# A change to a kernel

A Trainium2 kernel in raw Bass. Each change is traced through the code before it is run; then its result is given, and at the end why.

## The inputs

From the reference program:

~~~python
D_MODEL = 1024
BATCH = 1
SEQ = 512
DEPTH = 2
GDN_HEADS = 8
GDN_HEAD_DIM = 128
GDN_WIDTH = GDN_HEADS * GDN_HEAD_DIM
CONV_K = 4
GDN_CHUNK = 64
DSA_HEADS = 8
DSA_HEAD_DIM = 128
DSA_WIDTH = DSA_HEADS * DSA_HEAD_DIM
IDX_HEADS = 8
IDX_HEAD_DIM = 64
TOPK_MAX = 256
DSA_QBLK = 64
ROPE_THETA = 10000.0
FF_DIM = -(-8 * D_MODEL // (3 * 256)) * 256
NORM_EPS = 1e-6
IN_SIZES = (
    3 * GDN_WIDTH,
    GDN_WIDTH,
    GDN_HEADS,
    GDN_HEADS,
    3 * DSA_WIDTH,
    IDX_HEADS * IDX_HEAD_DIM,
    IDX_HEAD_DIM,
    IDX_HEADS,
    D_MODEL,
    D_MODEL,
)
IN_COLS = 3 * GDN_WIDTH + GDN_WIDTH + 2 * GDN_HEADS + 3 * DSA_WIDTH + IDX_HEADS * IDX_HEAD_DIM + IDX_HEAD_DIM + IDX_HEADS + 2 * D_MODEL
kernel_name = "hybrid_gdn_dsa_gated_block"
_drawn_inputs = setup_inputs
def setup_inputs(seed: int = 0) -> dict:
    key = jax.random.key(seed)
    ks = jax.random.split(key, 15)
    f32 = jnp.float32
    def normal(k, shape, scale):
        return jax.random.normal(k, shape, f32) * scale
    def gain(k, shape):
        return 1.0 + 0.02 * jax.random.normal(k, shape, f32)
    x = normal(ks[0], (BATCH, SEQ, D_MODEL), 1.0)
    norm_mix = gain(ks[1], (DEPTH, D_MODEL))
    w_in = normal(ks[2], (DEPTH, D_MODEL, IN_COLS), D_MODEL ** -0.5)
    conv_w = normal(ks[3], (DEPTH, CONV_K, 3 * GDN_WIDTH), CONV_K ** -0.5)
    a_log = jnp.log(jax.random.uniform(ks[4], (DEPTH, GDN_HEADS), f32, minval=1.0, maxval=16.0))
    dt = jnp.exp(jax.random.uniform(ks[5], (DEPTH, GDN_HEADS), f32, minval=math.log(1e-3), maxval=math.log(1e-1)))
    dt_bias = dt + jnp.log(-jnp.expm1(-dt))
    gdn_norm = gain(ks[6], (DEPTH, GDN_HEAD_DIM))
    w_out_gdn = normal(ks[7], (DEPTH, GDN_WIDTH, D_MODEL), GDN_WIDTH ** -0.5)
    w_out_dsa = normal(ks[8], (DEPTH, DSA_WIDTH, D_MODEL), DSA_WIDTH ** -0.5)
    w_o = normal(ks[9], (DEPTH, D_MODEL, D_MODEL), D_MODEL ** -0.5)
    norm_ffn = gain(ks[10], (DEPTH, D_MODEL))
    w_gate_up = normal(ks[11], (DEPTH, D_MODEL, 2 * FF_DIM), D_MODEL ** -0.5)
    w_down = normal(ks[12], (DEPTH, FF_DIM, D_MODEL), FF_DIM ** -0.5)
    norm_final = gain(ks[13], (D_MODEL,))
    return {"x": x, "norm_mix": norm_mix, "w_in": w_in, "conv_w": conv_w, "a_log": a_log,
            "dt_bias": dt_bias, "gdn_norm": gdn_norm, "w_out_gdn": w_out_gdn, "w_out_dsa": w_out_dsa,
            "w_o": w_o, "norm_ffn": norm_ffn, "w_gate_up": w_gate_up, "w_down": w_down,
            "norm_final": norm_final}
def setup_inputs(seed=0):
    import zlib
    import numpy as np
    out = dict(_drawn_inputs(seed))
    spreads = {}
    factors = {'gdn_norm': 4.998, 'norm_final': 7.504, 'norm_ffn': 3.983}
    for name, (base, spread) in spreads.items():
        noise = np.random.default_rng([zlib.crc32(name.encode()), seed]).standard_normal(out[name].shape)
        drawn = base * np.exp(spread * noise) if base else spread * noise
        out[name] = __import__('jax').numpy.asarray(drawn.astype(out[name].dtype))
    for name, factor in factors.items():
        out[name] = (out[name] * factor).astype(out[name].dtype)
    return out
~~~

## The kernel

This version passes the check below. Parts that the changes do not touch are left out, as marked.

~~~python
from contextlib import ExitStack
import numpy as np
import concourse.bass as bass
from concourse import mybir
P = 128
F32 = mybir.dt.float32
F32R = mybir.dt.float32r
ALU = mybir.AluOpType
ACT = mybir.ActivationFunctionType
DEPTH, SEQ, D = 2, 512, 1024
KD = D // P
NH, HD = 8, 128
NC = SEQ // P
IH, IHD = 8, 64
TOPK = min(256, SEQ // 4)
FF = 2816
KF = FF // P
# ... lines 18 to 20 left out
FILL = -3.0e38
# ... lines 22 to 28 stand in the diff
T_WO = KD
T_UP = 2 * KF
T_DOWN = KF
T0_GDN = T_IDX
T0_DSA = T0_GDN + T_GDN
T0_MERGE = T0_DSA + T_DSA
# ... lines 35 to 41 stand in the diff
V_MIX = 0
V_FFN = V_MIX + KD
V_CONV = V_FFN + KD
# ... lines 45 to 47 left out
VECS = V_DT + NH
LEVELS = [1, 2, 4, 8, 16, 32, 64]
M_ID, M_ONE, M_INCL, M_STRICT, M_CNEG, M_LEVEL = 0, 1, 2, 3, 4, 5
MATS = M_LEVEL + len(LEVELS)
TOPK_TILES = (1, 2, 3)
ROUNDS = TOPK // 8 // PAIRS
class Steps:
    def __init__(self, sem, names):
        self.sem, self.names = sem, names
        self.start = len(names) + 1
        self.at = {n: self.start + i + 1 for i, n in enumerate(names)}
        assert len(self.at) == len(names)
        self.cursor = 0
    def after(self, turn, name):
        return turn * len(self.names) + self.at[name]
    def done(self, turns):
        return turns * len(self.names) + self.start
    def step(self, name):
        assert self.names[self.cursor % len(self.names)] == name, (name, self.names[self.cursor % len(self.names)])
        self.cursor += 1
        return self.sem
def hybrid_trunk(nc, x_t, w_tiles, vecs_in, mats_in, rope_in, out_t):
    with ExitStack() as ctx:
        sem_of = lambda name: ctx.enter_context(nc.semaphore(name))
# ... lines 72 to 84 left out
        xn_hi = sb("xn_hi", [KD, SEQ], F32R)
        squares = sb("squares", [KD, SEQ], at=place[0])
        xn_lo = sb("xn_lo", [KD, SEQ], F32R)
        w_raw = [sb(f"w_raw{i}", [KD, P]) for i in range(AHEAD)]
        w_hi = [sb(f"w_hi{i}", [KD, P], F32R) for i in range(AHEAD)]
        w_lo = [sb(f"w_lo{i}", [KD, P], F32R) for i in range(AHEAD)]
        mats = sb("mats", [MATS, P])
        rope = sb("rope", [4, SEQ])
        vecs_all = sb("vecs_all", [DEPTH * VECS + KD])
# ... lines 94 to 116 left out
        sq = sb("normalised", [KD, SEQ], at=slot(0))
# ... lines 118 to 167 left out
        sg_a = sb("sg_a", [KD, SEQ], at=sg0)
# ... lines 169 to 172 left out
        oa_lo = sb("oa_lo", [NH, SEQ], F32R, at=slot(0))
        mg_hi = sb("mg_hi", [KD, SEQ], F32R, at=sg0)
        ob_lo = sb("ob_lo", [NH, SEQ], F32R, at=ob0)
        oa_hi = sb("oa_hi", [NH, SEQ], F32R, at=rest0)
        ob_hi = sb("ob_hi", [NH, SEQ], F32R, at=rest0 + NH * KB2)
        mg_lo = sb("mg_lo", [KD, SEQ], F32R, at=rest0 + 2 * NH * KB2)
        m_a = [sb(f"m_a{j}", [SEQ], at=front0 + j * KB2) for j in range(2)]
        m_g = [sb(f"m_g{j}", [SEQ], at=front0 + (2 + j) * KB2) for j in range(2)]
# ... lines 181 to 186 left out
        bank = [ctx.enter_context(nc.psum_tensor(f"bank{b}", [P, SEQ], F32)) for b in range(8)]
        dense = bank[:2]
# ... lines 189 to 193 left out
        def over_free(col):
            return col.unsqueeze(2).to_broadcast([P, NC, P])
        def odd_blocks(x, L):
            return x[:, :, :].rearrange("p c (g two b) -> p (c g) two b", two=2, b=LEVELS[L])[:, :, 1, :]
# ... lines 198 to 203 stand in the diff
        s_hi = sem_of("w_hi_done")
        s_lo = sem_of("w_lo_done")
        s_tile = sem_of("tile_product_done")
        s_pad = sem_of("padding_set")
        s_vec = sem_of("layer_vectors_set")
        every_step = {"act": [], "dve": [], "pe": [], "pool": []}
        def steps(name, names):
            made = Steps(sem_of(name), names)
            every_step[name.rsplit("_", 1)[1]].append(made)
            return made
        ks = range(KD)
# ... lines 215 to 220 left out
        def two_of(*names):
# ... lines 222 to 229 stand in the diff
                      + ["k2", "exp_x", "exp_alog", "exp_b", "ln", "egam", "ekd", "etot"]
# ... lines 231 to 256 left out
        dsa_v = steps("dsa_dve", ["held"] + [m for t in qt4 for m in (f"m{t}", f"n{t}")] + [m for t in qt4 for m in (f"i{t}", f"p{t}")])
        dsa_a = steps("dsa_act", ["vt"] + [f"e{t}" for t in qt4] + [f"T{t}" for t in qt4] + ["o"])
# ... lines 259 to 265 stand in the diff
        dn_p = steps("down_pe", [f"m{m}" for m in range(KD - 1)])
        dn_v = steps("down_dve", [f"h{m}" for m in ks])
# ... lines 268 to 273 left out
        class Plan:
            def __init__(self, tiles):
                total = sum(FILL_WEIGHT.get(n, 1) for n in SPOTS)
                upto = [round(tiles * 3 * KD * sum(FILL_WEIGHT.get(n, 1) for n in SPOTS[:i + 1]) / total) for i in range(len(SPOTS))]
                self.products = {n: b - a for n, a, b in zip(SPOTS, [0, *upto], upto)}
                end = [next(i for i, n in enumerate(upto) if n >= 3 * KD * (m + 1)) for m in range(tiles)]
                self.ends = {n: [m for m in range(tiles) if SPOTS[end[m]] == n] for n in SPOTS}
                self.steps = {n: [] for n in SPOTS}
                if tiles == len(FR):
                    for m in CV:
                        for d, what in enumerate(("t0_", "t1_", "t2_", "tanh", "silu")):
                            self.steps[SPOTS[min(end[m] + 1 + d, end[m + 1])]].append((m, what))
        block = ctx.enter_context(nc.Block())
        @block.sync
# ... lines 288 to 297 stand in the diff
                    src = w_tiles[bass.ds(2 * i + j, 1)].rearrange("a p k m -> (a p) k m")
                    sp.dma_start(w_raw[j][:], src).then_inc(landed[j], 16)
            for k in ks:
                sp.wait_ge(fin_v.sem, fin_v.after(0, f"y{k}"))
# ... lines 302 to 304 left out
        def _(pool):
            start_counts(pool, "pool")
            def w_lo_of(tile, j):
                pool.wait_ge(s_hi, tile + 1)
                nc.gpsimd.tensor_tensor(w_lo[j][:], w_raw[j][:], w_hi[j][:].bitcast(F32), ALU.subtract).then_inc(s_lo, 1)
# ... lines 310 to 323 stand in the diff
                            pool.wait_ge(gdn_v.sem, gdn_v.after(t, f"at{s}"))
                        elif L == 2:
# ... lines 326 to 342 left out
                for L in LV:
# ... lines 344 to 354 left out
                    if L < LV[-1]:
# ... lines 356 to 362 stand in the diff
            w_lo_of(1, 1)
            with pool.Fori(0, DEPTH) as l:
                xn_lo_of(2 * l)
                plain(l, 0, T0_GDN + 8)
                with pool.Fori(0, PAIRS - 1) as i:
                    gdn(l, i, T0_GDN + 8 + 8 * i, 8)
# ... lines 369 to 375 stand in the diff
        def _(act):
# ... lines 377 to 382 left out
            def tile_done(l, n):
                act.wait_ge(s_tile, l * TILES + n + 1)
            def next_hi(l, n, j):
                w_hi_of(l * TILES + n + AHEAD, j)
# ... lines 387 to 403 left out
            def index(l):
                for j in range(5):
# ... lines 406 to 408 left out
                    copy(ix0[j % 2][:], dense[j % 2][:]).then_inc(idx_a.step(f"x{j}"), 1)
                    swap(ixs[j % 2], dense[j % 2], IHD // 2, P if j < 4 else IHD).then_inc(idx_a.step(f"xs{j}"), 1)
# ... lines 411 to 417 stand in the diff
                nc.scalar.activation(small[:, 8, :].rearrange("p (c h) -> p c h", c=NC), ab_col[:, :, NH:], ACT.Exp, scale=-1.0).then_inc(idx_a.step("exp_b"), 1)
# ... lines 419 to 422 left out
                act.wait_ge(idx_v.sem, idx_v.after(l, "togo"))
# ... lines 424 to 429 stand in the diff
                        act.wait_ge(idx_v.sem, idx_v.after(l, "acc%d_%d" % IR[u - 2]))
                    n = (t + 1) * P
                    nc.scalar.activation(irl[u % 2][:, :n], bank[2 + u % 4][:, :n], ACT.Relu).then_inc(idx_a.step(f"relu{t}_{i}"), 1)
            def front(l, i, m, during):
                ft = l * PAIRS + i
# ... lines 435 to 441 stand in the diff
                    else:
                        act.wait_ge(gdn_v.sem, gdn_v.done(l * PAIRS))
                    copy(z_raw[s][:], chunks(dense[j])).then_inc(front_a.step(f"raw{m}"), 1)
                else:
                    b = CV.index(m) % 2
                    if CV.index(m) >= 2:
                        act.wait_ge(front_v.sem, front_v.after(ft, f"silu{CV[CV.index(m) - 2]}"))
                    else:
                        act.wait_ge(front_v.sem, front_v.after(ft, "conv_w"))
                    copy(x_raw[b][:, CONV - 1:CONV - 1 + SEQ], dense[j][:]).then_inc(front_a.step(f"raw{m}"), 1)
                    tap = hconv[:, s, "qkv".index(n), CONV - 1:CONV]
                    copy(conv_acc[b][:], dense[j][:], scale=tap).then_inc(front_a.step(f"tap{m}"), 1)
            def front_tanh(l, i, m):
                ft = l * PAIRS + i
                b = CV.index(m) % 2
                act.wait_ge(front_v.sem, front_v.after(ft, f"t2_{m}"))
                nc.scalar.activation(conv_tanh[b][:], conv_acc[b][:], ACT.Tanh, scale=0.5).then_inc(front_a.step(f"tanh{m}"), 1)
# ... lines 459 to 510 left out
            def dsa_front(l, hd, m):
# ... lines 512 to 521 left out
                elif m == 2:
                    if not isinstance(hd, int):
                        act.wait_ge(dsa_p.sem, dsa_p.after(t - 1, "vt"))
                    copy(dv[:], dense[j][:]).then_inc(dsa_fa.step("xv"), 1)
# ... lines 526 to 532 stand in the diff
                copy(v_tok[:], chunks(bank[2])).then_inc(dsa_a.step("vt"), 1)
                if ahead:
                    dsa_front(l, hd + 1, 0)
                for q in qt4:
                    n = (q + 1) * P
                    act.wait_ge(dsa_v.sem, dsa_v.after(t, f"n{q}"))
                    nc.scalar.activation(s_m[q][:, :n], s_m[q][:, :n], ACT.Exp, bias=soft[:, 1, q:q + 1],
                                                   scale=HD ** -0.5, accum_out=soft[:, 2, q:q + 1]).then_inc(dsa_a.step(f"e{q}"), 1)
                if ahead:
                    dsa_front(l, hd + 1, 1)
                for q in qt4:
                    act.wait_ge(dsa_p.sem, dsa_p.after(t, f"T{q}"))
                    copy(p_t[q][:, :q + 1, :], chunks(bank[3 + q])[:, :q + 1, :]).then_inc(dsa_a.step(f"T{q}"), 1)
                    if q == 1 and ahead:
                        dsa_front(l, hd + 1, 2)
                act.wait_ge(dsa_p.sem, dsa_p.after(t, f"O{NC - 1}"))
                copy(o_b[:, bass.ds(hd, 1), :] if not isinstance(hd, int) else o_b[:, hd:hd + 1, :],
                               bank[7][:].unsqueeze(1)).then_inc(dsa_a.step("o"), 1)
                if ahead:
                    dsa_front(l, hd + 1, 3)
            def merge(l, i):
# ... lines 554 to 584 stand in the diff
                with act.Fori(0, PAIRS - 1) as i:
                    gdn(l, i, 8, lambda m: front(l, i + 1, m, True))
# ... lines 587 to 590 left out
                for w, src, dst in (("a", o_a, oa_hi), ("b", o_b, ob_hi)):
                    for k in ks:
# ... lines 593 to 598 left out
                        copy(dst[:, k, :], src[:, k, :]).then_inc(split_a.step(f"{w}{k}"), 1)
                with act.Fori(0, KD // 2) as i:
# ... lines 601 to 609 stand in the diff
                    for j in range(2):
                        n = T0_UP + 4 * i + 2 * j
# ... lines 612 to 628 stand in the diff
            start_counts(dve, "dve")
            V = nc.vector
            def tt_(out, a, b, op):
                return V.tensor_tensor(out, a, b, op)
# ... lines 633 to 639 left out
            def stats(turn):
# ... lines 641 to 645 left out
                tt_(chunks(rms_diag), ident.unsqueeze(1).to_broadcast([P, NC, P]),
                    over_free(rms_col[:, 2, :]), ALU.mult).then_inc(rms_v.step("diag"), 1)
                dve.wait_ge(rms_p.sem, rms_p.after(turn, "bc"))
            def rms(turn, gain0):
# ... lines 650 to 659 stand in the diff
                tt_(xs[:rows, :], xs[:rows, :], sin[:rows], ALU.mult).then_inc(steps_.step(names[1]), 1)
                dve.wait_ge(steps_.sem, steps_.after(turn, names[1]))
                tt_(out, out, xs[:rows, :], ALU.add).then_inc(steps_.step(names[2]), 1)
            def index(l):
# ... lines 664 to 714 left out
                V.tensor_copy(cols[:, :, 3, :], bank[4][:, :32].rearrange("p (c h) -> p h c", c=NC)).then_inc(idx_v.step("gam"), 1)
# ... lines 716 to 721 stand in the diff
                    if i == 0:
                        ins = V.tensor_scalar(left[t][:], irl[u % 2][:, :n], w_col[:, t, 0:1], None, ALU.mult)
                    else:
                        ins = stt(left[t][:], irl[u % 2][:, :n], w_col[:, t, i:i + 1], left[t][:], ALU.mult, ALU.add)
# ... lines 726 to 730 left out
            def front_start(l, i):
                ft = l * PAIRS + i
                dve.wait_ge(front_a.sem, front_a.done(ft))
                dst = hconv[:].rearrange("p s n t -> p (s n t)")
                if isinstance(i, int):
                    src = vec[:, V_CONV + 24 * i:V_CONV + 24 * i + 24]
                else:
                    src = vec[:, bass.ds(V_CONV + 24 * i, 24)]
                V.tensor_copy(dst, src).then_inc(front_v.step("conv_w"), 1)
                dve.wait_ge(front_v.sem, front_v.after(ft, "conv_w"))
            def front(l, i, m, what, during):
                ft = l * PAIRS + i
                s, n = FR[m]
                b = CV.index(m) % 2
                if what == "silu":
                    dve.wait_ge(front_a.sem, front_a.after(ft, f"tanh{m}"))
                    if during:
                        dve.wait_ge(gdn_p.sem, gdn_p.after(ft - 1, f"{'vt' if n == 'v' else 'qk'}{s}"))
                        if n == "q":
                            dve.wait_ge(gdn_g.sem, gdn_g.after(ft - 1, f"qd{s}"))
                    dst = {"q": q_f, "k": k_f, "v": v_f}[n][s]
                    stt(dst[:].rearrange("p c t -> p (c t)"), conv_tanh[b][:], 1.0, conv_acc[b][:], ALU.add, ALU.mult).then_inc(front_v.step(f"silu{m}"), 1)
                    return
                k = int(what[1])
                if k == 0:
                    dve.wait_ge(front_a.sem, front_a.after(ft, f"tap{m}"))
                else:
                    dve.wait_ge(front_v.sem, front_v.after(ft, f"t{k - 1}_{m}"))
                back = CONV - 2 - k
                stt(conv_acc[b][:], x_raw[b][:, back:back + SEQ], hconv[:, s, "qkv".index(n), back:back + 1],
                    conv_acc[b][:], ALU.mult, ALU.add).then_inc(front_v.step(f"{what}{m}"), 1)
# ... lines 762 to 926 left out
            def merge(l, i):
                t = l * (KD // 2) + i
# ... lines 929 to 939 stand in the diff
                    dve.wait_ge(mrg_a.sem, mrg_a.after(t - 1, f"hi{jm}"))
                    tt_(m_m[jm][:], m_a[jm][:], m_g[jm][:], ALU.add).then_inc(mrg_v.step(f"m{jm}"), 1)
                    dve.wait_ge(mrg_v.sem, mrg_v.after(t, f"m{jm}"))
                    dve.wait_ge(mrg_a.sem, mrg_a.after(t, f"hi{jm}"))
                    tt_(mg_lo[:, m, :], m_m[jm][:].unsqueeze(1), mg_hi[:, m, :].bitcast(F32), ALU.subtract).then_inc(mrg_v.step(f"lo{jm}"), 1)
# ... lines 945 to 951 stand in the diff
                dve.wait_ge(s_vec, l + 1)
                rms(l * 2, V_MIX)
                for b in range(2):
# ... lines 955 to 964 stand in the diff
# ... lines 965 to 1003 left out
            for k in ks:
                g0 = DEPTH * VECS + k
                stt(sq[:, k, :], h[:, k, :], vecs_all[:, g0:g0 + 1], bank[3][:], ALU.mult, ALU.mult).then_inc(fin_v.step(f"y{k}"), 1)
        @block.tensor
        def _(pe):
            start_counts(pe, "pe")
# ... lines 1010 to 1038 stand in the diff
            def stats(turn):
                for tk in range(NC):
                    tokens = slice(tk * P, (tk + 1) * P)
                    if tk == 0:
                        pe.wait_ge(rms_v.sem, rms_v.after(turn, f"sum{KD - 2}"))
                        pe.wait_ge(rms_a.sem, rms_a.after(turn, f"sq{KD - 1}"))
                    mm(bank[2][:, tk:tk + 1], squares[:, 0, tokens], ones[:, 0:1], True, False)
                    last = mm(bank[2][:, tk:tk + 1], squares[:, KD - 1, tokens], ones[:, 0:1], False, True)
# ... lines 1047 to 1057 stand in the diff
                return last
            def per_chunk(dst, lhsT, rhs):
# ... lines 1060 to 1062 left out
            def index(l, d):
# ... lines 1064 to 1073 stand in the diff
                pe.wait_ge(idx_v.sem, idx_v.after(l, "g"))
                mm(bank[4][:, 0:32], mats[:, M_INCL, :], small[:, 14, :])
                mm(bank[4][:, 32:64], ones, small[:, 14, :]).then_inc(idx_p.step("cum"), 1)
# ... lines 1077 to 1082 stand in the diff
                    mm(bank[2 + u % 4][:, :n], iq[r:r + IHD, i // 2, t * P:(t + 1) * P], ik[r:r + IHD, :n]).then_inc(idx_p.step(f"lg{t}_{i}"), 1)
            def front(l, i, during):
                def bank_free(m):
                    ft = l * PAIRS + i
                    if m >= 2:
                        n = FR[m - 2][1]
                        pe.wait_ge(front_a.sem, front_a.after(ft, f"tap{m - 2}" if n != "z" else f"raw{m - 2}"))
                    elif during:
# ... lines 1091 to 1097 stand in the diff
                    if m >= 2:
                        pe.wait_ge(dsa_fa.sem, dsa_fa.after(t, f"xs{'qk'[m - 2]}"))
                    elif isinstance(hd, int):
# ... lines 1101 to 1107 stand in the diff
                d.issue(dense_after["start"])
# ... lines 1109 to 1209 left out
            def dsa(l, hd, d):
                t = l * NH + hd
                def fill(n):
                    if d:
                        d.issue(n)
# ... lines 1215 to 1218 left out
                pe.wait_ge(dsa_fv.sem, dsa_fv.after(t, "k"))
# ... lines 1220 to 1240 stand in the diff
                index(l, first_pair)
                first_pair.finish()
# ... lines 1243 to 1248 left out
                with pe.Fori(0, KD // 2) as i:
# ... lines 1250 to 1287 stand in the diff
                    mm(out, w_hi[j][:, m, :], hi, first, False)
                    mm(out, w_hi[j][:, m, :], lo, False, False)
                    return mm(out, w_lo[j][:, m, :], hi, False, last)
                def down(k, first):
                    for j in range(2):
                        pe.wait_ge(s_lo, l * TILES + T0_DOWN + k + j + 1)
# ... lines 1294 to 1315 stand in the diff
    parts = []
# ... lines 1317 to 1326 left out
def weight_tiles(w_in, w_out_gdn, w_out_dsa, w_o, w_gate_up, w_down):
    def cut(w):
        return w.reshape(KD, P, -1, P).transpose(2, 1, 0, 3)
    def padded(*parts):
        w = np.zeros((D, P), np.float32)
        w[:, :sum(p.shape[1] for p in parts)] = np.concatenate(parts, 1)
        return cut(w)
    gw = NH * HD
    tiles = []
# ... lines 1336 to 1348 stand in the diff
    j, i = np.mgrid[:P, :P]
    mats = np.zeros((MATS, P, P), np.float32)
    mats[M_ID] = i == j
    mats[M_ONE] = 1
    mats[M_INCL] = i >= j
    mats[M_STRICT] = i > j
    mats[M_CNEG] = np.where(i > j, NEG, 0)
# ... lines 1356 to 1385 left out
~~~

## The check

Each version is built for the chip and then run in the instruction-level simulator with its race detector on. The run must end, and the outputs must be finite and agree with the reference within bounds. A version can fail by a data race, a semaphore race, a deadlock, NaN or inf, wrong values, a read of memory that it has not written, or a refusal by the build. The simulator fills memory that was never written with NaN and refuses most reads of bytes that still belong to an earlier tile. The race detector takes semaphore waits and drains, with what follows from them, as order. Queue order serves between TensorE's matmuls and transposes, except in the row-tile case below; on another engine it does not order a compute instruction's write after an earlier compute instruction's read, whatever the distance. It also counts as data races, when nothing orders them, two engines on one PSUM bank and 32-partition quadrant, reads included; two matmuls from different row tiles of one tiling mode into one bank and quadrant; and two Pool instructions in which different Q7 cores both read or both write the same 16 partitions, the cores being counted from each operand's start partition. A wait on an engine's compute instruction covers its earlier compute instructions. Most reads of SBUF or PSUM bytes last written under another tensor's name are refused, padding included.

## Change 1, to the kernel above

~~~diff
--- before.py
+++ after.py
@@ -22,7 +22,7 @@
 NOT_TAKEN = -3.15e38
 TAKEN = -3.3e38
 PAIRS = NH // 2
-T_IDX = 6
+T_IDX = 5
 T_GDN = 4 * NH
 T_DSA = 4 * NH
 T_MERGE = 3 * KD
@@ -35,7 +35,9 @@
 T0_WO = T0_MERGE + T_MERGE
 T0_UP = T0_WO + T_WO
 T0_DOWN = T0_UP + T_UP
-TILES = T0_DOWN + T_DOWN
+T_PAD = (T0_DOWN + T_DOWN) % 2
+TILES = T0_DOWN + T_DOWN + T_PAD
+assert T_PAD == 1
 AHEAD = 2
 BANKED = T0_DOWN
 TILE_COLS = KD * P
@@ -198,6 +200,7 @@
         def mat4(j):
             return mats[:, j, :].unsqueeze(1).to_broadcast([P, NC, P])
         s_in = sem_of("constants_landed")
+        s_rope = sem_of("rope_landed")
         s_x = [sem_of(f"x_landed{k}") for k in range(KD // 2)]
         s_out = sem_of("output_stored")
         landed = [sem_of(f"w_landed{i}") for i in range(AHEAD)]
@@ -222,8 +225,9 @@
             return [f"{n}{j}" for j in range(2) for n in names]
         rms_a = steps("rms_act", [f"sq{k}" for k in ks] + ["sqrt"] + [f"hi{k}" for k in ks])
         rms_v = steps("rms_dve", [f"sum{k}" for k in range(1, KD - 1)] + ["var", "rstd", "diag", "y0", "y1"]
-                      + [m for k in range(1, KD - 2, 2) for m in (f"y{k + 1}", f"lo{k}", f"y{k + 2}")] + [f"lo{KD - 1}"])
-        rms_g = steps("rms_pool", [f"lo{k}" for k in ks if k % 2 == 0])
+                      + ["lo0", "y2", "y3", "lo2", "y4", "y5", "lo4", "y6", "y7", "lo7"])
+        POOL_LO = (1, 3, 5, 6)
+        rms_g = steps("rms_pool", [f"lo{k}" for k in POOL_LO])
         rms_p = steps("rms_pe", ["ss", "bc"])
         IR = [(t, i) for t in TOPK_TILES for i in range(IH)]
         idx_a = steps("idx_act", [n for j in range(5) for n in (f"x{j}", f"xs{j}")]
@@ -259,7 +263,7 @@
         split_a = steps("split_act", [f"{w}{k}" for w in "ab" for k in ks])
         split_v = steps("split_dve", [f"{w}{k}" for w in "ab" for k in ks])
         mrg_a = steps("merge_act", [m for j in range(2) for m in (f"g{j}", f"hi{j}")])
-        mrg_v = steps("merge_dve", [m for j in range(2) for m in (f"a{j}", f"g{j}", f"b{j}", f"m{j}", f"lo{j}")])
+        mrg_v = steps("merge_dve", [m for j in range(2) for m in (f"g{j}", f"a{j}", f"b{j}", f"m{j}", f"lo{j}")])
         wo_v = steps("wo_dve", [f"h{m}" for m in ks])
         ffn_a = steps("ffn_act", two_of("tanh", "hi"))
         ffn_v = steps("ffn_dve", two_of("gate", "mid", "lo"))
@@ -288,10 +292,11 @@
         def _(sp):
             for k in range(0, KD, 2):
                 sp.dma_start(h[:, k:k + 2, :], x_t[:, k:k + 2, :]).then_inc(s_x[k // 2], 16)
-            for dst, src in ((mats, mats_in), (vecs_all, vecs_in), (rope, rope_in)):
+            for dst, src in ((mats, mats_in), (vecs_all, vecs_in)):
                 sp.dma_start(dst[:], src).then_inc(s_in, 16)
             for j in range(AHEAD):
                 sp.dma_start(w_raw[j][:], w_tiles[j]).then_inc(landed[j], 16)
+            sp.dma_start(rope[:], rope_in).then_inc(s_rope, 16)
             with sp.Fori(1, DEPTH * TILES // 2 + 1) as i:
                 for j in range(AHEAD):
                     sp.wait_ge(s_lo, 2 * i - 1 + j)
@@ -310,14 +315,16 @@
             def plain(l, first, count):
                 with pool.Fori(0, count // 2) as i:
                     for j in range(2):
-                        w_lo_of(l * TILES + first + AHEAD + 2 * i + j, j)
+                        w_lo_of(l * TILES + first + AHEAD + 2 * i + j, (first + j) % 2)
+                if count % 2:
+                    w_lo_of(l * TILES + first + AHEAD + count - 1, (first + count - 1) % 2)
             def gdn(l, i, first, tiles):
                 t = l * PAIRS + i
                 plan = Plan(tiles)
                 def stages(*names):
                     for n in names:
                         for m in plan.ends[n]:
-                            w_lo_of(l * TILES + first + AHEAD + m, m % 2)
+                            w_lo_of(l * TILES + first + AHEAD + m, (T0_GDN + m) % 2)
                 def mask(L):
                     for s in range(2):
                         if L == 0:
@@ -356,7 +363,7 @@
                         stages(f"T{L}_")
                 stages(*STAGES[STAGES.index("w"):])
             def xn_lo_of(turn):
-                for k in range(0, KD, 2):
+                for k in POOL_LO:
                     pool.wait_ge(rms_a.sem, rms_a.after(turn, f"hi{k}"))
                     nc.gpsimd.tensor_tensor(xn_lo[:, k, :], sq[:, k, :], xn_hi[:, k, :].bitcast(F32), ALU.subtract).then_inc(rms_g.step(f"lo{k}"), 1)
             w_lo_of(0, 0)
@@ -369,7 +376,7 @@
                 gdn(l, PAIRS - 1, T0_DSA, 4)
                 plain(l, T0_DSA + 4, T0_UP - T0_DSA - 4 - AHEAD)
                 for j in range(AHEAD):
-                    w_lo_of(l * TILES + T0_UP + j, j)
+                    w_lo_of(l * TILES + T0_UP + j, (T0_UP + j) % 2)
                 xn_lo_of(2 * l + 1)
                 plain(l, T0_UP, TILES - T0_UP)
         @block.scalar
@@ -411,7 +418,6 @@
                     next_hi(l, j, j % 2)
                 act.wait_ge(idx_v.sem, idx_v.after(l, "r4"))
                 copy(ik[IHD:, :], ik[:IHD, :]).then_inc(idx_a.step("k2"), 1)
-                next_hi(l, 5, 1)
                 act.wait_ge(idx_v.sem, idx_v.after(l, "abs"))
                 nc.scalar.activation(small[:, 3, :], small[:, 2, :], ACT.Exp, scale=-1.0).then_inc(idx_a.step("exp_x"), 1)
                 nc.scalar.activation(small[:, 9, 0:NH], vec[:, V_ALOG:V_ALOG + NH], ACT.Exp).then_inc(idx_a.step("exp_alog"), 1)
@@ -424,6 +430,8 @@
                 nc.scalar.activation(cols[:, :, 1, :], cols[:, :, 3, :], ACT.Exp).then_inc(idx_a.step("egam"), 1)
                 nc.scalar.activation(cols[:, :, 2, :], small[:, 11, :].rearrange(by_head, c=NC), ACT.Exp).then_inc(idx_a.step("ekd"), 1)
                 nc.scalar.activation(col_total[:], small[:, 10, :].rearrange(by_head, c=NC), ACT.Exp).then_inc(idx_a.step("etot"), 1)
+                front_tanh(l, 0, 0)
+                front(l, 0, 1, False)
                 for u, (t, i) in enumerate(IR):
                     act.wait_ge(idx_p.sem, idx_p.after(l, f"lg{t}_{i}"))
                     if u >= 2:
@@ -435,7 +443,7 @@
                 s, n = FR[m]
                 j = m % 2
                 tile_done(l, T0_GDN + 8 * i + m)
-                next_hi(l, T0_GDN + 8 * i + m, j)
+                next_hi(l, T0_GDN + 8 * i + m, (T0_GDN + m) % 2)
                 if n == "z":
                     if during:
                         act.wait_ge(gdn_v.sem, gdn_v.after(ft - 1, f"zact{s}"))
@@ -526,7 +534,7 @@
                 else:
                     act.wait_ge(dsa_fv.sem, dsa_fv.done(t))
                     nc.scalar.activation(d_tanh[:], dense[j][:], ACT.Tanh, scale=0.5).then_inc(dsa_fa.step("ga"), 1)
-                next_hi(l, tile, j)
+                next_hi(l, tile, (T0_DSA + m) % 2)
             def dsa(l, hd, ahead):
                 t = l * NH + hd
                 act.wait_ge(dsa_p.sem, dsa_p.after(t, "vt"))
@@ -554,31 +562,32 @@
                 t = l * (KD // 2) + i
                 for jm in range(2):
                     n = T0_MERGE + 6 * i + 3 * jm
+                    slot_of = lambda d: (T0_MERGE + 3 * jm + d) % 2
                     tile_done(l, n)
-                    next_hi(l, n, jm)
+                    next_hi(l, n, slot_of(0))
+                    act.wait_ge(mrg_v.sem, mrg_v.after(t - 1, f"b{jm}"))
+                    nc.scalar.activation(m_g[jm][:], bank[3 * jm][:], ACT.Tanh, scale=0.5).then_inc(mrg_a.step(f"g{jm}"), 1)
                     tile_done(l, n + 1)
-                    act.wait_ge(mrg_v.sem, mrg_v.after(t - 1, f"b{jm}"))
-                    nc.scalar.activation(m_g[jm][:], bank[3 * jm + 1][:], ACT.Tanh, scale=0.5).then_inc(mrg_a.step(f"g{jm}"), 1)
-                    next_hi(l, n + 1, (jm + 1) % 2)
+                    next_hi(l, n + 1, slot_of(1))
                     tile_done(l, n + 2)
-                    next_hi(l, n + 2, jm)
+                    next_hi(l, n + 2, slot_of(2))
                     act.wait_ge(mrg_v.sem, mrg_v.after(t, f"m{jm}"))
                     copy(mg_hi[:, bass.ds(2 * i + jm, 1), :], m_m[jm][:].unsqueeze(1)).then_inc(mrg_a.step(f"hi{jm}"), 1)
             def only_hi(l, first, count):
                 with act.Fori(0, count // 2) as i:
                     for j in range(2):
-                        next_hi(l, first + 2 * i + j, j)
+                        next_hi(l, first + 2 * i + j, (first + j) % 2)
             for k in ks:
                 act.wait_ge(s_x[k // 2], 16)
                 square(k)
-            act.wait_ge(s_in, 48)
+            act.wait_ge(s_in, 32)
             w_hi_of(0, 0, first=True)
             w_hi_of(1, 1, first=True)
             with act.Fori(0, DEPTH) as l:
                 rms(l * 2)
                 index(l)
-                for m in range(8):
-                    if m:
+                for m in range(1, 8):
+                    if m > 1:
                         front(l, 0, m, False)
                     if m in CV:
                         front_tanh(l, 0, m)
@@ -601,9 +610,11 @@
                     merge(l, i)
                 for m in ks:
                     tile_done(l, T0_WO + m)
-                    next_hi(l, T0_WO + m, m % 2)
+                    if m < KD - 1:
+                        next_hi(l, T0_WO + m, (T0_WO + m) % 2)
                     act.wait_ge(wo_v.sem, wo_v.after(l, f"h{m}"))
                     square(m)
+                next_hi(l, T0_UP - 1, (T0_UP - 1) % 2)
                 rms(l * 2 + 1)
                 with act.Fori(0, KF // 2) as i:
                     t = l * (KF // 2) + i
@@ -612,17 +623,17 @@
                         tile_done(l, n)
                         act.wait_ge(ffn_v.sem, ffn_v.after(t - 1, f"gate{j}"))
                         nc.scalar.activation(f_tanh[j][:], bank[2 * j][:], ACT.Tanh, scale=0.5).then_inc(ffn_a.step(f"tanh{j}"), 1)
-                        next_hi(l, n, 0)
-                        next_hi(l, n + 1, 1)
+                        next_hi(l, n, T0_UP % 2)
+                        next_hi(l, n + 1, (T0_UP + 1) % 2)
                         act.wait_ge(ffn_v.sem, ffn_v.after(t, f"mid{j}"))
                         copy(mid_hi[:, bass.ds(2 * i + j, 1), :], f_mid[j][:].unsqueeze(1)).then_inc(ffn_a.step(f"hi{j}"), 1)
                 only_hi(l, T0_DOWN, T_DOWN - 2)
                 for m in ks:
                     act.wait_ge(dn_v.sem, dn_v.after(l, f"h{m}"))
                     square(m)
-                for j in range(2):
-                    tile_done(l, TILES - 2 + j)
-                    next_hi(l, TILES - 2 + j, j)
+                for n in range(T0_DOWN + T_DOWN - 2, TILES):
+                    tile_done(l, n)
+                    next_hi(l, n, n % 2)
             rms_root(2 * DEPTH)
         @block.vector
         def _(dve):
@@ -650,10 +661,10 @@
                 stats(turn)
                 for k in ks:
                     stt(sq[:, k, :], h[:, k, :], vec[:, gain0 + k:gain0 + k + 1], bank[3][:], ALU.mult, ALU.mult).then_inc(rms_v.step(f"y{k}"), 1)
-                    if k in (2, 4, 6, 7):
-                        odd = k if k == KD - 1 else k - 1
-                        dve.wait_ge(rms_a.sem, rms_a.after(turn, f"hi{odd}"))
-                        tt_(xn_lo[:, odd, :], sq[:, odd, :], xn_hi[:, odd, :].bitcast(F32), ALU.subtract).then_inc(rms_v.step(f"lo{odd}"), 1)
+                    if k in (1, 3, 5, 7):
+                        mine = k if k == KD - 1 else k - 1
+                        dve.wait_ge(rms_a.sem, rms_a.after(turn, f"hi{mine}"))
+                        tt_(xn_lo[:, mine, :], sq[:, mine, :], xn_hi[:, mine, :].bitcast(F32), ALU.subtract).then_inc(rms_v.step(f"lo{mine}"), 1)
             def rotary(steps_, turn, out, x0, xs, cos, sin, names, rows=P):
                 tt_(out, x0[:rows, :], cos[:rows], ALU.mult).then_inc(steps_.step(names[0]), 1)
                 dve.wait_ge(steps_.sem, steps_.after(turn, names[0]))
@@ -716,6 +727,8 @@
                 dve.wait_ge(idx_v.sem, idx_v.after(l, "gam"))
                 tt_(sm(11), sm(10), bank[4][:, :32], ALU.subtract).then_inc(idx_v.step("togo"), 1)
                 dve.wait_ge(idx_v.sem, idx_v.after(l, "togo"))
+                for what in ("t0_", "t1_", "t2_"):
+                    front(l, 0, 0, what, False)
                 for u, (t, i) in enumerate(IR):
                     dve.wait_ge(idx_a.sem, idx_a.after(l, f"relu{t}_{i}"))
                     n = (t + 1) * P
@@ -929,11 +942,11 @@
                 n0 = l * TILES + T0_MERGE + 6 * i
                 for jm in range(2):
                     m = bass.ds(2 * i + jm, 1)
-                    dve.wait_ge(s_tile, n0 + 3 * jm + 1)
-                    tt_(m_a[jm][:].unsqueeze(1), bank[3 * jm][:].unsqueeze(1), sg_a[:, m, :], ALU.mult).then_inc(mrg_v.step(f"a{jm}"), 1)
                     dve.wait_ge(mrg_a.sem, mrg_a.after(t, f"g{jm}"))
                     V.tensor_scalar(m_g[jm][:], m_g[jm][:], 0.5, 0.5, ALU.mult, ALU.add).then_inc(mrg_v.step(f"g{jm}"), 1)
-                    dve.wait_ge(mrg_v.sem, mrg_v.after(t, f"g{jm}"))
+                    dve.wait_ge(s_tile, n0 + 3 * jm + 2)
+                    tt_(m_a[jm][:].unsqueeze(1), bank[3 * jm + 1][:].unsqueeze(1), sg_a[:, m, :], ALU.mult).then_inc(mrg_v.step(f"a{jm}"), 1)
+                    dve.wait_ge(mrg_v.sem, mrg_v.after(t, f"a{jm}"))
                     dve.wait_ge(s_tile, n0 + 3 * jm + 3)
                     tt_(m_g[jm][:], bank[3 * jm + 2][:], m_g[jm][:], ALU.mult).then_inc(mrg_v.step(f"b{jm}"), 1)
                     dve.wait_ge(mrg_v.sem, mrg_v.after(t, f"b{jm}"))
@@ -945,7 +958,7 @@
                     dve.wait_ge(mrg_v.sem, mrg_v.after(t, f"lo{jm}"))
             for k in range(1, KD - 1):
                 sum_squares(0, k)
-            dve.wait_ge(s_in, 48)
+            dve.wait_ge(s_in, 32)
             with dve.Fori(0, DEPTH) as l:
                 dve.wait_ge(dn_v.sem, dn_v.done(l))
                 V.tensor_copy(vec[:], vecs_all[:, bass.ds(VECS * l, VECS)]).then_inc(s_vec, 1)
@@ -955,10 +968,12 @@
                     V.memset(x_raw[b][:, 0:CONV - 1], 0.0).then_inc(s_pad, 1)
                 dve.wait_ge(s_pad, 2 * l + 2)
                 front_start(l, 0)
+                dve.wait_ge(s_rope, 16)
                 index(l)
                 for m in CV:
                     for what in ("t0_", "t1_", "t2_", "silu"):
-                        front(l, 0, m, what, False)
+                        if m or what == "silu":
+                            front(l, 0, m, what, False)
                 with dve.Fori(0, PAIRS - 1) as i:
                     gdn(l, i, 8, None)
                 gdn(l, PAIRS - 1, 4, lambda m: dsa_front(l, 0, m))
@@ -1010,29 +1025,28 @@
             def mm(out, lhsT, rhs, start=True, stop=True):
                 return nc.tensor.matmul(out, lhsT, rhs, start=start, stop=stop)
             class Dense:
-                def __init__(self, l, first, tiles, bank_free, x=None, x_ready=None, banks=dense, last_counts=1):
-                    self.banks, self.tiles = banks, tiles
-                    self.last_counts = last_counts
+                def __init__(self, l, first, slot0, tiles, bank_free, x=None, x_ready=None, banks=dense):
+                    self.banks, self.slot0 = banks, slot0
                     self.products = tiles * 3 * KD
                     self.l, self.first, self.bank_free = l, first, bank_free
                     self.x = x or (lambda m: (xn_hi, xn_lo))
-                    self.x_ready = x_ready or (lambda m, k: None)
+                    self.x_ready = x_ready or (lambda m, k, low: None)
                     self.n = 0
                 def issue(self, count):
                     for n in range(self.n, min(self.n + count, self.products)):
                         m, k, p = n // (3 * KD), n // 3 % KD, n % 3
-                        j = m % 2
+                        j = (self.slot0 + m) % 2
                         if k == 0 and p == 0:
                             pe.wait_ge(s_lo, self.l * TILES + self.first + m + 1)
                             self.bank_free(m)
-                        if p == 0:
-                            self.x_ready(m, k)
-                        w = w_lo if p == 2 else w_hi
+                        if p != 1:
+                            self.x_ready(m, k, p == 2)
+                        w = w_lo if p == 1 else w_hi
                         hi, lo = self.x(m)
-                        ins = mm(self.banks[m % len(self.banks)][:], w[j][:, k, :], (lo if p == 1 else hi)[:, k, :],
+                        ins = mm(self.banks[m % len(self.banks)][:], w[j][:, k, :], (lo if p == 2 else hi)[:, k, :],
                                  start=(k == 0 and p == 0), stop=(k == KD - 1 and p == 2))
                         if k == KD - 1 and p == 2:
-                            ins.then_inc(s_tile, self.last_counts if m == self.tiles - 1 else 1)
+                            ins.then_inc(s_tile, 1)
                     self.n += count
                 def finish(self):
                     self.issue(self.products - self.n)
@@ -1047,11 +1061,13 @@
                 last.then_inc(rms_p.step("ss"), 1)
                 pe.wait_ge(rms_v.sem, rms_v.after(turn, "diag"))
                 mm(bank[3][:], ones, rms_diag[:]).then_inc(rms_p.step("bc"), 1)
-            def xn_ready(turn, k):
-                if k % 2:
+            def xn_ready(turn, k, low):
+                if not low:
+                    pe.wait_ge(rms_a.sem, rms_a.after(turn, f"hi{k}"))
+                elif k in POOL_LO:
+                    pe.wait_ge(rms_g.sem, rms_g.after(turn, f"lo{k}"))
+                else:
                     pe.wait_ge(rms_v.sem, rms_v.after(turn, f"lo{k}"))
-                else:
-                    pe.wait_ge(rms_g.sem, rms_g.after(turn, f"lo{k}"))
             def columns(dst, src):
                 for c in range(NC):
                     last = nc.tensor.transpose(chunks(dst)[:, c, :], src[:, c, :], ident)
@@ -1064,10 +1080,10 @@
                 def bank_free(m):
                     if m >= 2:
                         pe.wait_ge(idx_a.sem, idx_a.after(l, f"xs{m - 2}"))
-                def x_ready(m, k):
+                def x_ready(m, k, low):
                     if m == 0:
-                        xn_ready(2 * l, k)
-                Dense(l, 0, T_IDX - 1, bank_free, x_ready=x_ready, last_counts=2).finish()
+                        xn_ready(2 * l, k, low)
+                Dense(l, 0, 0, T_IDX, bank_free, x_ready=x_ready).finish()
                 pe.wait_ge(idx_a.sem, idx_a.after(l, "x4"))
                 columns(bank[2], chunks(ix0[0])).then_inc(idx_p.step("w_tr"), 1)
                 d.issue(6 * KD)
@@ -1077,6 +1093,8 @@
                 pe.wait_ge(idx_a.sem, idx_a.after(l, "k2"))
                 pe.wait_ge(idx_v.sem, idx_v.after(l, "togo"))
                 for u, (t, i) in enumerate(IR):
+                    if u == 4:
+                        d.issue(3 * KD)
                     if u >= 4:
                         pe.wait_ge(idx_a.sem, idx_a.after(l, "relu%d_%d" % IR[u - 4]))
                     n, r = (t + 1) * P, (i % 2) * IHD
@@ -1091,7 +1109,7 @@
                         pe.wait_ge(front_a.sem, front_a.after(ft - 1, ("tap6", "raw7")[m]))
                     else:
                         pe.wait_ge(idx_a.sem, idx_a.after(l, ("xs4", "xs3")[m]))
-                return Dense(l, T0_GDN + 8 * i, 8, bank_free)
+                return Dense(l, T0_GDN + 8 * i, T0_GDN, 8, bank_free)
             def dsa_front(l, hd):
                 def bank_free(m):
                     t = l * NH + hd
@@ -1101,7 +1119,7 @@
                         pe.wait_ge(front_a.sem, front_a.after((l + 1) * PAIRS - 1, ("tap6", "raw7")[m]))
                     else:
                         pe.wait_ge(dsa_fa.sem, dsa_fa.after(t - 1, ("xv", "ga")[m]))
-                return Dense(l, T0_DSA + 4 * hd, 4, bank_free)
+                return Dense(l, T0_DSA + 4 * hd, T0_DSA, 4, bank_free)
             def gdn(l, i, d, tiles):
                 t = l * PAIRS + i
                 dense_after = Plan(tiles).products
@@ -1220,21 +1238,21 @@
                 for q in qt4:
                     n = (q + 1) * P
                     mm(bank[3 + q][:, :n], rq[:, q * P:(q + 1) * P], rk[:, :n]).then_inc(dsa_p.step(f"S{q}"), 1)
-                    fill(10 if q < NC - 1 else 18)
+                    fill(8 if q < NC - 1 else 15)
                 for q in qt4:
                     pe.wait_ge(dsa_v.sem, dsa_v.after(t, f"p{q}"))
                     for b in range(q + 1):
                         last = nc.tensor.transpose(chunks(bank[3 + q])[:, b, :], s_m[q][:, b * P:(b + 1) * P], ident)
                     last.then_inc(dsa_p.step(f"T{q}"), 1)
-                    fill(7)
+                    fill(8)
                     pe.wait_ge(dsa_a.sem, dsa_a.after(t, f"T{q}"))
                     for b in range(q + 1):
                         last = mm(chunks(bank[7])[:, q, :], v_tok[:, b, :], p_t[q][:, b, :], b == 0, b == q)
                     last.then_inc(dsa_p.step(f"O{q}"), 1)
-                    fill(7 if q < NC - 1 else 0)
+                    fill(6 if q < NC - 1 else 0)
                 if d:
                     d.finish()
-            pe.wait_ge(s_in, 48)
+            pe.wait_ge(s_in, 32)
             stats(0)
             with pe.Fori(0, DEPTH) as l:
                 first_pair = front(l, 0, False)
@@ -1250,38 +1268,40 @@
                     t = l * (KD // 2) + i
                     def bank_free(m):
                         pe.wait_ge(dsa_fa.sem, dsa_fa.done((l + 1) * NH))
-                        if m % 3 == 1:
+                        if m % 3 == 0:
                             pe.wait_ge(mrg_a.sem, mrg_a.after(t - 1, f"g{m // 3}"))
                         else:
-                            pe.wait_ge(mrg_v.sem, mrg_v.after(t - 1, f"{'a b'[m % 3]}{m // 3}"))
+                            pe.wait_ge(mrg_v.sem, mrg_v.after(t - 1, f"{' ab'[m % 3]}{m // 3}"))
                     def x(m):
-                        return ((oa_hi, oa_lo), (xn_hi, xn_lo), (ob_hi, ob_lo))[m % 3]
-                    def x_ready(m, k):
-                        if m in (0, 2):
-                            pe.wait_ge(split_v.sem, split_v.after(l, f"{'ab'[m // 2]}{k}"))
-                    Dense(l, T0_MERGE + 6 * i, 6, bank_free, x, x_ready, bank[:6]).finish()
+                        return ((xn_hi, xn_lo), (oa_hi, oa_lo), (ob_hi, ob_lo))[m % 3]
+                    def x_ready(m, k, low):
+                        if m in (1, 2):
+                            made = split_v if low else split_a
+                            pe.wait_ge(made.sem, made.after(l, f"{' ab'[m]}{k}"))
+                    Dense(l, T0_MERGE + 6 * i, T0_MERGE, 6, bank_free, x, x_ready, bank[:6]).finish()
                 def wo_bank_free(m):
                     if m < 4:
                         last_merge = (l + 1) * (KD // 2) - 1
-                        if m == 1:
-                            pe.wait_ge(mrg_a.sem, mrg_a.after(last_merge, "g0"))
+                        if m % 3 == 0:
+                            pe.wait_ge(mrg_a.sem, mrg_a.after(last_merge, f"g{m // 3}"))
                         else:
-                            pe.wait_ge(mrg_v.sem, mrg_v.after(last_merge, ("a0", None, "b0", "a1")[m]))
+                            pe.wait_ge(mrg_v.sem, mrg_v.after(last_merge, ("a0", "b0")[m - 1]))
                     else:
                         pe.wait_ge(wo_v.sem, wo_v.after(l, f"h{m - 4}"))
-                def merged_ready(m, k):
+                def merged_ready(m, k, low):
                     if m == 0:
-                        pe.wait_ge(mrg_v.sem, mrg_v.after(l * (KD // 2) + k // 2, f"lo{k % 2}"))
-                Dense(l, T0_WO, KD, wo_bank_free, lambda m: (mg_hi, mg_lo), merged_ready, bank[:4]).finish()
+                        made = mrg_v if low else mrg_a
+                        pe.wait_ge(made.sem, made.after(l * (KD // 2) + k // 2, f"{'lo' if low else 'hi'}{k % 2}"))
+                Dense(l, T0_WO, T0_WO, KD, wo_bank_free, lambda m: (mg_hi, mg_lo), merged_ready, bank[:4]).finish()
                 pe.wait_ge(wo_v.sem, wo_v.after(l, f"h{KD - 2}"))
                 stats(2 * l + 1)
                 with pe.Fori(0, KF // 2) as i:
                     def bank_free(m):
                         pe.wait_ge(ffn_v.sem, ffn_v.after(l * (KF // 2) + i - 1, f"{('gate', 'mid')[m % 2]}{m // 2}"))
-                    def x_ready(m, k):
+                    def x_ready(m, k, low):
                         if m == 0:
-                            xn_ready(2 * l + 1, k)
-                    Dense(l, T0_UP + 4 * i, 4, bank_free, x_ready=x_ready, banks=bank[:4]).finish()
+                            xn_ready(2 * l + 1, k, low)
+                    Dense(l, T0_UP + 4 * i, T0_UP, 4, bank_free, x_ready=x_ready, banks=bank[:4]).finish()
                 def down_products(out, j, m, kk, first, last):
                     one = slice(kk, kk + 1) if isinstance(kk, int) else bass.ds(kk, 1)
                     hi, lo = (x[:, one, :].rearrange("p a t -> p (a t)") for x in (mid_hi, mid_lo))
@@ -1294,22 +1314,28 @@
                         for m in ks:
                             if first and j == 0 and m < 4:
                                 pe.wait_ge(ffn_v.sem, ffn_v.after((l + 1) * (KF // 2) - 1, ("gate0", "mid0", "gate1", "mid1")[m]))
-                            ins = down_products(bank[m][:], j, m, k + j, first and j == 0, False)
+                            ins = down_products(bank[m][:], (T0_DOWN + j) % 2, m, k + j, first and j == 0, False)
                         ins.then_inc(s_tile, 1)
                 down(0, True)
                 with pe.Fori(1, KF // 2 - 1) as i:
                     down(2 * i, False)
                 pe.wait_ge(ffn_v.sem, ffn_v.done((l + 1) * (KF // 2)))
-                pe.wait_ge(s_lo, (l + 1) * TILES)
+                pe.wait_ge(s_lo, l * TILES + T0_DOWN + T_DOWN - 1)
+                lead = 5
+                for m in range(lead):
+                    down_products(bank[m][:], T0_DOWN % 2, m, KF - 2, False, False)
                 for m in ks:
-                    ins = down_products(bank[m][:], 0, m, KF - 2, False, False)
-                    if m == KD - 1:
-                        ins.then_inc(s_tile, 1)
-                    ins = down_products(bank[m][:], 1, m, KF - 1, False, True)
-                    if m == KD - 1:
-                        ins.then_inc(s_tile, 1)
+                    if m == 0:
+                        pe.wait_ge(s_lo, l * TILES + T0_DOWN + T_DOWN)
+                    ins = down_products(bank[m][:], (T0_DOWN + 1) % 2, m, KF - 1, False, True)
+                    if m < KD - 1:
+                        ins.then_inc(dn_p.step(f"m{m}"), 1)
                     else:
-                        ins.then_inc(dn_p.step(f"m{m}"), 1)
+                        ins.then_inc(s_tile, 1 + T_PAD)
+                    if m + lead < KD:
+                        ins = down_products(bank[m + lead][:], T0_DOWN % 2, m + lead, KF - 2, False, False)
+                        if m + lead == KD - 1:
+                            ins.then_inc(s_tile, 1)
                 pe.wait_ge(dn_v.sem, dn_v.after(l, "h3"))
                 stats(2 * l + 2)
 def layer_vectors(norm_mix, norm_ffn, conv_w, gdn_norm, a_log, dt_bias, norm_final):
@@ -1336,13 +1362,14 @@
     for l in range(DEPTH):
         sizes = (gw, gw, gw, gw, NH, NH, gw, gw, gw, IH * IHD, IHD, IH, D, D)
         qa, ka, va, z, a, b, qb, kb, vb, qi, ki, wi, ga, gb = np.split(w_in[l], np.cumsum(sizes)[:-1], 1)
-        tiles += [cut(qi), padded(ki, wi, a, b), padded(np.zeros((D, P), np.float32))]
+        tiles += [cut(qi), padded(ki, wi, a, b)]
         tiles.append(np.stack([cut(x) for x in (va, ka, qa, z)], 1).reshape(-1, P, KD, P))
         tiles.append(np.stack([cut(x) for x in (qb, kb, vb, ga)], 1).reshape(-1, P, KD, P))
-        tiles.append(np.stack([cut(x) for x in (w_out_gdn[l], gb, w_out_dsa[l])], 1).reshape(-1, P, KD, P))
+        tiles.append(np.stack([cut(x) for x in (gb, w_out_gdn[l], w_out_dsa[l])], 1).reshape(-1, P, KD, P))
         tiles.append(cut(w_o[l]))
         tiles.append(np.stack([cut(w_gate_up[l][:, :FF]), cut(w_gate_up[l][:, FF:])], 1).reshape(-1, P, KD, P))
         tiles.append(w_down[l].reshape(KF, P, KD, P))
+        tiles.append(np.zeros((T_PAD, P, KD, P), np.float32))
     tiles.append(np.zeros((AHEAD, P, KD, P), np.float32))
     return np.ascontiguousarray(np.concatenate(tiles))
 def constant_matrices():
~~~

### Trace

1. Diff in order.
 - T_IDX 6→5; T_PAD and TILES; s_rope split from s_in.
 - rms_v and rms_g names with POOL_LO; mrg_v order g, a, b, m, lo.
 - SP: rope DMA after the first weights.
 - Pool: odd `plain`, slot parity in `gdn`, POOL_LO.
 - ACT: `next_hi(l, 5, 1)` removed; tanh 0 and front 1 moved into `index`; slots by tile parity; merge tanh on `bank[3 * jm]`; wo's last next_hi moved; tail loop to TILES.
 - DVE: lo of 0, 2, 4, 7; s_in 32; s_rope wait; t0..t2 of m=0 inside `index`; merge g before a.
 - PE: product order hi·hi, w_lo·hi, w_hi·lo; split x_ready; an issue at u == 4; new fill counts; gb first in merge; wo waits; down tail with lead 5.
 - Host: pad moved to the layer's end; gb first.

2. Offsets. T0_GDN = 5, T0_DSA = 37, T0_MERGE = 69, T0_WO = 93, T0_UP = 101, T0_DOWN = 145, end 167, so T_PAD = 1 and TILES = 168. Host tiles per layer are 4+1+32+32+24+8+44+22+1 = 168. TILES is even, so a tile's slot is its parity in both layers, as SP's `2 * i + j` loads it.

3. Does Pool meet every tile in order and in the right slot? `plain(l, 0, 13)` gives tiles 2..13, then tile 14 in slot (0+12)%2 = 0. The three gdn trips give 15..38; tile 15 uses (5+0)%2 = 1. The last gdn gives 39..42. `plain(l, 41, 58)` gives 43..100, with 43 in slot 1. Then come 101, 102, then `plain(l, 101, 67)`: 103..168, and the leftover 101+2+66 = 169 in slot 167%2 = 1. The next layer starts at 2, and 168, 169 are its 0 and 1. The sequence is complete.

4. ACT slots. Index next_hi makes 2..6. The removed call made tile 7; front m=0 now makes it through `next_hi(l, T0_GDN + 8 * i + m, ...)`, slot 1. Merge: 69+3jm+d parity. In wo, 93..99 in the loop and 100 afterwards give 95..102. Up: n odd, slots 1 and 0. `only_hi(l, 145, 20)` makes 147..166, and the tail n = 165, 166, 167 makes 167, 168, 169. w_hi_of's own waits are in omitted lines; its call sites without tile_done, such as only_hi, are unchanged in kind.

5. s_tile count. Index adds 5 at one each, Dense adds one per tile up to 145, and `down` adds 20: 165. The tail's KF-2 product into bank 7 is issued at m=2 (m+lead = 7): 166. At m=7 it adds 1+T_PAD = 2: 168. PE waits for s_lo 166 (tile 165) and 167 (tile 166), both made by only_hi. Tile 165 uses slot 1 and tile 166 slot 0. Each bank gets KF-2 before KF-1: banks 0..4 by the lead, 5, 6, 7 at m = 0, 1, 2. dn_p runs m0..m6 in order. The Trainium skill's TensorE page says matmuls complete in program order, so the bank 7 increment covers all reads of that slot.

6. rms names. The loop emits y0, y1, lo0, y2, y3, lo2, y4, y5, lo4, y6, y7, lo7, matching the list. Pool makes 1, 3, 5, 6. `xn_ready` waits rms_a for hi, then rms_g or rms_v for lo before p == 2, while p == 1 reads w_lo and hi, covered by s_lo and p == 0. All k are covered in tile m=0.

7. Early front in index. Could the engines block each other? DVE after togo runs t0..t2 of m=0, which wait for tap0. The old loop skipped front for m=0, and the printed numbering leaves no room for it after the relu loop, so that call sits in an omitted part of ACT's index. ACT then does tanh 0 (waits t2_0) and front 1 (tile 6, issued by PE in `d.issue(6 * KD)` before the logits). PE at u == 4 takes tile 7 into bank 0, after tap0. None of these waits on a later relu. Of DVE's steps, front 1 waits only conv_w. The name order raw0, tap0, tanh0, raw1 is unchanged, and DVE's t2_0 then silu0 likewise. x_raw's pad is set before index and awaited on s_pad. Where conv_acc[1] and conv_tanh[0] lie relative to index scratch is in omitted placement lines.

8. s_rope. Two DMAs make s_in 32 and the rope alone 16. DVE waits `s_rope, 16` before `index`, whose rotary reads rope. The printed s_in waits are all 32.

9. Merge. Bank 0 is now gb and no longer waits for the split. Who may still read bank 0? `dsa_fa.done((l + 1) * NH)` closes ACT's dense reads. Banks 1..5 come after tile 1, whose x_ready waits split_a for every k, and so after the DSA reads. ACT writes m_g after `b` of t-1; DVE's later read in `m` at t-1 was awaited by ACT before its hi copy. DVE waits a{jm}, which covers g{jm}, before `b`. sg_a[m] is read at `a`, and mg_hi[m] over the same bytes is written only after m{jm}. wo's banks 0 and 3 wait mrg_a g0 and g1, 1 and 2 wait a0 and b0: each matches its last reader. next_hi precedes each dependent wait, so tile n+2 is not starved.

10. DSA fills. ACT runs `dsa_front(l, hd + 1, 1)` before the T0 copy; it needs 48 products (two tiles). PE waits for dsa_a T0 after the S fills 8·3+15 = 39 plus the T fill 8: 47. Before the change, the S fills alone were 48. If nothing is filled earlier, PE waits for T0 while ACT waits for the 48th product, a hang. Four omitted lines (1215 to 1218) lie between `fill`'s definition and the wait for "k", and one fill of at least 1 there closes it. The printed fills total 39+32+18 = 89 against 96, so a hidden fill of about 7 would make the new counts balance; old counts gave 97 on their own. The printed lines do not settle it.

11. The other DSA boundaries. Tile 0 (24) is complete after three S fills, before ACT needs it for the exps. Tile 2 (72): with 47+f at T0, 53+f after O0, 61+f after T1, 67+f after O1, and T2's fill reaches 75+f before PE waits on T2, so tile 2 needs no hidden fill. The last part comes from `d.finish()`.

12. Weighing. Parity, counts, names and banks all close in the printed lines. The one live place is the 47 of 48 products in step 10, a deadlock unless the omitted lines hold a fill; the balance of the new totals leans towards one. The riskiest new access otherwise is PE's gb product into bank 0 before the split, closed by the dsa_fa.done wait. The forecast is a pass, with a hang as the main alternative.

Verdict before the run: it passes the check (chance of passing: 62 in 100).

### Result

The version deadlocked.

~~~text
DeadlockException: Deadlock detected!
simulate(): machine quiescent with 12 timeline(s) still parked — deadlock:
  Core 0: ACT waits for PE, PE waits for ACT.
  The program has branches, so an instruction said to be still to come may never run.
  Core 0: ACT is stuck at I-1778 (EventSemaphore, just before kernel.py:395): tile_product_done (Sem111) is 42 and must be >= 43. PE I-4630 (Matmult, kernel.py:1026) adds 1 on each pass of its loop, and PE is stuck in that loop at I-6706; 52 more instructions would add to it.
  Core 0: PE is stuck at I-6706 (Matmult, kernel.py:1026): dsa_act (Sem133) is 16 and must be >= 17. ACT I-1724 (Activation, kernel.py:395) adds 1 on each pass of its loop, and ACT is stuck in that loop at I-1778; 19 more instructions would add to it.
  Core 0: SP is stuck at I-7953 (FusedRegOps, just before kernel.py:304): w_lo_done (Sem110) is 44 and must be >= 45. PL I-303 (TensorTensor, kernel.py:314) adds 1 on each pass of its loop, and PL is stuck in that loop at I-577; 21 more instructions would add to it.
  Core 0: PL is stuck at I-577 (TensorTensor, kernel.py:314): w_hi_done (Sem109) is 44 and must be >= 45. ACT I-728 (Activation, kernel.py:389) adds 1 on each pass of its loop, and ACT is stuck in that loop at I-1778; 51 more instructions would add 
~~~

## Trying a fix

Step 10 found this. ACT wants `tile_product_done` 43 (tile 42, the next head's tile 1) and PE wants `dsa_act` 17 (`T0` of turn 0). Change 1's fills give 8·3+15+8 = 47 products, so no hidden fill existed. One more must precede `T0`; the last S fill is the place.

~~~diff
--- before.py
+++ after.py
@@ -1239,5 +1239,5 @@
                     n = (q + 1) * P
                     mm(bank[3 + q][:, :n], rq[:, q * P:(q + 1) * P], rk[:, :n]).then_inc(dsa_p.step(f"S{q}"), 1)
-                    fill(8 if q < NC - 1 else 15)
+                    fill(8 if q < NC - 1 else 16)
                 for q in qt4:
                     pe.wait_ge(dsa_v.sem, dsa_v.after(t, f"p{q}"))
~~~

The S fills give 40 products and the first T fill makes 48, so tile 42 is counted before PE waits for `T0`. Tile 2 is complete at 76 products, before the wait for `T2`; `finish` supplies the last six of 96. At the wait for `p2` only 68 are issued, which is safe unless omitted DVE code needs tile 2 first. The later merge and down phases have not yet run, and a second fault there is the main risk. Chance of passing: 77 in 100.

The patched version passed the check.

The run confirms that one more product in the last S fill removes the cycle, and that the merge and down phases complete in the simulator; the patched version was not run on a chip. The patch cures the fault and gives up no part of the change: PE issues 40 products, not 39, before its wait for `p0`. One more in the q = 0 T fill, `fill(8)`, would also make 48, but no run tested it.

## Why change 1 failed

A product that the other engine needs before it can satisfy a wait has to be issued before that wait, since PE runs its stream in order and a fill behind the wait cannot help. Here ACT calls `dsa_front(l, hd + 1, 1)` before its T0 copy, and that call needs two tiles, 2·24 products. In the first kernel 10·3 + 18 = 48 reached that number before any T wait. A chip would hang too (not run): the Trainium skill's page on debugging hangs names unsatisfiable semaphore waits as a cause.

The trace in hindsight. Step 10 did the deciding sum and named the hang, then set it aside: "a hidden fill of about 7 would make the new counts balance". It took the printed fills as having to add up to 96. Nothing requires that, because `if d: d.finish()` issues whatever remains: 96 − 89 = 7 in the failing version and 6 in the patched version. The first kernel's printed counts total 30 + 18 + 28 + 21 = 97 without any hidden fill, and its S fills reach exactly 48. That fit argued against a hidden fill, and step 10 had both figures in hand.

Step 12 then called the one-product shortfall the one live place, yet let the supposed balance of the totals turn it into a mere alternative to a pass. Step 11's sums for the later boundaries hold: without a hidden fill PE would have 75 products by its T2 wait, against 72 for the third tile. The parity and count checks of steps 2 to 5 recount correctly.

To carry over. When a change retunes how many dense matmuls are interleaved between handshakes, sum the products issued before each PE wait and compare with what the other engine needs before it can satisfy that wait. A final `finish()` makes the total come out and says nothing about those intermediate points.
